# A change to a kernel

A Trainium2 kernel in Tile. Each change is traced through the code before it is run; then its result is given, and at the end why.

## The inputs

From the reference program:

~~~python
D_MODEL = 1024
BATCH = 1
SEQ = 256
DEPTH = 1
DEC_BATCH = 8
DEC_SEQ = 4
PAST_LEN = 256
PAGE_SIZE = 128
HEAD_DIM = 64
N_HEADS_SB = 8
N_HEADS_MOBA = 8
SB_WIDTH = N_HEADS_SB * HEAD_DIM
MOBA_WIDTH = N_HEADS_MOBA * HEAD_DIM
IN_WIDTH = 3 * SB_WIDTH + 3 * MOBA_WIDTH + 2 * D_MODEL
ROPE_DIM = HEAD_DIM // 4
ROPE_THETA = 500000.0
SB_Q_BLOCK = 128
MOBA_BLOCK = 256
MOBA_TOPK = 3
MOBA_Q_CHUNK = 16
N_GROUPS = 4
EXPERTS_PER_GROUP = 4
N_EXPERTS = N_GROUPS * EXPERTS_PER_GROUP
TOP_K_IN_GROUP = 2
D_EXPERT = 256
NORM_EPS = 1e-6
POOL_NUM = 5
POOL_DEN = 4
kernel_name = "stickbreak_moba_hiermoe_decode_step"
_drawn_inputs = setup_inputs
def setup_inputs(seed: int = 0) -> dict:
    key = jax.random.key(seed)
    ks = jax.random.split(key, 24)
    n_pages = PAST_LEN // PAGE_SIZE
    n_phys = (DEC_BATCH * n_pages * POOL_NUM) // POOL_DEN
    f32 = jnp.float32
    nrm = lambda k, shape, scale: jax.random.normal(k, shape, f32) * scale
    pool_shape = (DEPTH, n_phys, PAGE_SIZE, N_HEADS_SB, HEAD_DIM)
    pool_shape_m = (DEPTH, n_phys, PAGE_SIZE, N_HEADS_MOBA, HEAD_DIM)
    perm = jax.random.permutation(ks[6], n_phys)
    page_table = perm[:DEC_BATCH * n_pages].reshape(DEC_BATCH, n_pages).astype(jnp.int32)
    return {
        "x_prompt": nrm(ks[0], (BATCH, SEQ, D_MODEL), 1.0),
        "x_sample": nrm(ks[1], (DEC_BATCH, DEC_SEQ, D_MODEL), 1.0),
        "cache_sb_k": nrm(ks[2], pool_shape, 1.0),
        "cache_sb_v": nrm(ks[3], pool_shape, 1.0),
        "cache_moba_k": nrm(ks[4], pool_shape_m, 1.0),
        "cache_moba_v": nrm(ks[5], pool_shape_m, 1.0),
        "page_table": page_table,
        "g_mix": 1.0 + nrm(ks[7], (DEPTH, D_MODEL), 0.01),
        "w_in": nrm(ks[8], (DEPTH, D_MODEL, IN_WIDTH), D_MODEL ** -0.5),
        "w_proj_sb": nrm(ks[9], (DEPTH, SB_WIDTH, D_MODEL), SB_WIDTH ** -0.5),
        "w_proj_moba": nrm(ks[10], (DEPTH, MOBA_WIDTH, D_MODEL), MOBA_WIDTH ** -0.5),
        "w_out": nrm(ks[11], (DEPTH, D_MODEL, D_MODEL), D_MODEL ** -0.5),
        "g_ffn": 1.0 + nrm(ks[12], (DEPTH, D_MODEL), 0.01),
        "w_router_group": nrm(ks[13], (DEPTH, D_MODEL, N_GROUPS), D_MODEL ** -0.5),
        "b_router_group": nrm(ks[14], (DEPTH, N_GROUPS), 0.01),
        "w_router_expert": nrm(ks[15], (DEPTH, D_MODEL, N_EXPERTS), D_MODEL ** -0.5),
        "b_router_expert": nrm(ks[16], (DEPTH, N_EXPERTS), 0.01),
        "w_expert_gate": nrm(ks[17], (DEPTH, N_EXPERTS, D_MODEL, D_EXPERT), D_MODEL ** -0.5),
        "w_expert_up": nrm(ks[18], (DEPTH, N_EXPERTS, D_MODEL, D_EXPERT), D_MODEL ** -0.5),
        "w_expert_down": nrm(ks[19], (DEPTH, N_EXPERTS, D_EXPERT, D_MODEL), D_EXPERT ** -0.5),
        "g_final": 1.0 + nrm(ks[20], (D_MODEL,), 0.01),
    }
def setup_inputs(seed=0):
    import zlib
    import numpy as np
    out = dict(_drawn_inputs(seed))
    spreads = {}
    factors = {'b_router_expert': 6.313, 'g_final': 5.893}
    for name, (base, spread) in spreads.items():
        noise = np.random.default_rng([zlib.crc32(name.encode()), seed]).standard_normal(out[name].shape)
        drawn = base * np.exp(spread * noise) if base else spread * noise
        out[name] = __import__('jax').numpy.asarray(drawn.astype(out[name].dtype))
    for name, factor in factors.items():
        out[name] = (out[name] * factor).astype(out[name].dtype)
    return out
~~~

## The kernel

This version passes the check below. Parts that the changes do not touch are left out, as marked.

~~~python
from collections import deque
import numpy as np
import concourse.bass as bass
import concourse.tile as tile
from concourse import mybir
F32 = mybir.dt.float32
F32R = mybir.dt.float32r
BF16 = mybir.dt.bfloat16
I32 = mybir.dt.int32
AF = mybir.ActivationFunctionType
ALU = mybir.AluOpType
AX = mybir.AxisListType
PSUM = bass.MemoryType.PSUM
DRAM = bass.MemoryType.DRAM
D = 1024
NP_, NS = 256, 32
NT = NP_ + NS
NB, NQ = 8, 4
NH, HD = 8, 64
PAGE = 128
NPHYS = 20
NE, FE = 16, 256
CAP = 64
EPS = 1e-6
NEG = -1e30
TW = (128, 128, 32)
def const_blob():
    p = np.arange(128)
    cols = {}
    cols["ident"] = np.eye(128)
    cols["strict"] = np.where(p[None, :] < p[:, None], 0.0, NEG)
    cols["incl"] = np.where(p[None, :] <= p[:, None], 0.0, NEG)
    b, q = p // 32, p % 4
    c = np.arange(32)
    for g in range(2):
        same = (c[None, :] // 4) == (b[:, None] + 4 * g)
        cols[f"ns{g}"] = np.where(same & (c[None, :] % 4 < q[:, None]), 0.0, NEG)
        cols[f"ni{g}"] = np.where(same & (c[None, :] % 4 <= q[:, None]), 0.0, NEG)
    half = 8
    inv = np.float32(500000.0) ** (-np.arange(half, dtype=np.float32) / np.float32(half))
    for t in range(3):
        pos = (t * 128 + p if t < 2 else NP_ + p % 4).astype(np.float32)
        ang = (pos[:, None] * inv[None, :].astype(np.float32)).astype(np.float32)
        co, si = np.cos(ang), np.sin(ang)
        cols[f"rope{t}"] = np.concatenate([co, co, -si, si], axis=1)
    cols["mask8"] = (np.arange(8)[None, :] == (p[:, None] % 32) // 4)
    cols["sel"] = (np.arange(16)[None, :] == (b * 4 + q)[:, None])
    cols["tri"] = (p[:, None] < p[None, :])
    cols["tok"] = np.concatenate([np.stack([p, np.full(128, t), np.ones(128)], axis=1) for t in range(3)], axis=1)
    cols["pid2"] = p[:, None] % 64
    cols["io64"] = np.tile(1 + np.arange(64)[None, :], (128, 1))
    cols["g4"] = np.tile(np.arange(16)[None, :] // 4, (128, 1))
    cols["io16"] = np.tile(np.arange(16)[None, :], (128, 1))
    at, parts, off = {}, [], 0
    for k, v in cols.items():
        v = np.asarray(v, np.float32)
        at[k] = (off, off + v.shape[1])
        off += v.shape[1]
        parts.append(v)
    return np.ascontiguousarray(np.concatenate(parts, axis=1)), at
BLOB, AT = const_blob()
TC_ARGS = {"schedule_with_timeline_sim": True}
RINGS = (4, 2, 2)
class Driver:
    def __init__(self):
        self.now = 0.0
        self.dense = deque()
        self.streams = []
    def spawn(self, gen, delay=0.0):
        self.streams.append([self.now + delay, gen])
    def add(self, gen):
        self.dense.append(gen)
    def step_dense(self):
        while self.dense:
            try:
                self.now += next(self.dense[0])
                return True
            except StopIteration:
                self.dense.popleft()
        return False
    def run(self, drain_dense=True):
        while True:
            for st in self.streams:
                if st[0] <= self.now:
# ... lines 85 to 90 left out
                    break
            else:
                if not self.streams and not drain_dense:
                    return
# ... lines 95 to 99 left out
def build(tc, I, O):
    nc = tc.nc
    V = nc.vector
    mm = nc.tensor.matmul
    cst = tc.alloc_tile_pool(name="cst", bufs=1)
    wp = tc.alloc_tile_pool(name="wp", bufs=3)
    gx = tc.alloc_tile_pool(name="gx", bufs=1)
    gy = tc.alloc_tile_pool(name="gy", bufs=1)
    at = tc.alloc_tile_pool(name="at", bufs=1)
    ps = tc.alloc_tile_pool(name="ps", bufs=4, space=PSUM)
    dr = tc.alloc_tile_pool(name="dr", bufs=1, space=DRAM)
# ... lines 111 to 113 left out
    x2_d = dr.tile([NT, D + 4], F32, name="x2_d")
    NBUF = {"mm": 2, "at": 4, "ss": 1, "po": 1}
    def P(tag, name):
        return ps.tile([128, 512], F32, tag=tag, name=name, bufs=NBUF[tag])
    drv = Driver()
    xs = [at.tile([128, D], F32, tag="pg", name=f"xs{t}", bufs=5) for t in range(3)]
    blob = cst.tile([128, BLOB.shape[1]], F32, name="blob")
    gmix = cst.tile([128, 8], F32, name="gmix")
    ptb = cst.tile([128, 16], I32, name="ptb")
    nc.sync.dma_start(xs[0], I["x_prompt"][0:128, :])
    nc.scalar.dma_start(blob[:, 0:128], I["blob"][:, 0:128])
    nc.sync.dma_start(xs[1], I["x_prompt"][128:256, :])
    nc.scalar.dma_start(gmix, I["g_mix"].rearrange("(k p) -> p k", p=128))
    nc.sync.dma_start(xs[2][0:32], I["x_sample"])
    nc.scalar.dma_start(ptb, I["page_table"][None, :].broadcast_to([128, 16]))
    nc.scalar.dma_start(blob[:, 128:], I["blob"][:, 128:])
    def cc(name):
        a, b = AT[name]
        return blob[:, a:b]
    ident = cc("ident")
    bfc = cst.tile([128, 128 * 3 + 32 * 4], BF16, name="bfc")
# ... lines 135 to 138 left out
    rst1 = cst.tile([128, 128 + NT], F32, name="rst1")
    nc.gpsimd.memset(rst1, 1.0)
    nc.gpsimd.memset(rst1[:, 127:128], 0.0)
    rst, ones = rst1[:, 0:384], rst1[:, 128:128 + NT]
    epst = cst.tile([128, 1], F32, name="epst")
    V.memset(epst, EPS)
    st = cst.tile([128, 3, 4], F32, name="st")
    def rstd_of(ss, out, n):
        nc.scalar.activation(out, ss, AF.Ln, bias=epst[:n], scale=1.0 / D)
        nc.scalar.activation(out, out, AF.Exp, scale=-0.5)
    xT = gx.tile([128, 8, NT], F32, name="xT")
    xTh = gy.tile([128, 8, NT], F32R, tag="th", name="xTh")
    xTl = gy.tile([128, 8, NT], F32R, tag="tl", name="xTl")
    rb = cst.tile([128, NT], F32, name="rb")
    rb8 = cst.tile([128, NT], F32, name="rb8")
    xsrc = [xs[0], xs[1], xs[2][0:32]]
    raw_x = []
    for i in range(6):
        kk, t = divmod(i, 3)
        n = TW[t]
        cols = slice(t * 128, t * 128 + n)
        ks = slice(4 * kk, 4 * kk + 4)
        pt = P(("at", "at", "at", "at", "ss", "po")[i], f"xt{t}_{kk}")
        pv = pt[:, 0:4 * n].rearrange("p (k t) -> p k t", k=4)
        for k in range(4):
            nc.tensor.transpose(pv[:, k, :], xsrc[t][:, (4 * kk + k) * 128:(4 * kk + k + 1) * 128], ident[:n, :n])
        xg = at.tile([128, 4, 128], F32, tag="KT", name=f"xg{t}_{kk}", bufs=4)
        V.tensor_mul(xg[:, :, 0:n], pv, gmix[:, ks, None].broadcast_to([128, 4, n]))
        nc.scalar.copy(xTh[:, ks, cols], xg[:, :, 0:n])
        eng = nc.gpsimd if t == 0 else V
        eng.tensor_sub(xTl[:, ks, cols], xg[:, :, 0:n], xTh[:, ks, cols].bitcast(F32))
        raw_x.append((ks, cols, pv))
    pidx = cst.tile([128, NB], I32, name="pidx")
    for g in range(2):
        hs = slice(64 * g, 64 * g + 64)
        i = nc.gpsimd.tensor_scalar(pidx[hs], ptb[hs, g::2], float(PAGE // 2), cc("pid2")[hs], op0=ALU.mult, op1=ALU.add)
        tc.keep_in_program_order(i)
    tc.keep_in_program_order(nc.gpsimd.tensor_copy(bfc, blob[:, AT["ident"][0]:AT["ni1"][1]]))
    junk = at.tile([128, D], F32, tag="pg", name="junk", bufs=5)
    for t in range(3):
        n = TW[t]
        nc.scalar.activation(junk[:n], xsrc[t], AF.Square, accum_out=st[:n, t, 0:1])
        rstd_of(st[:n, t, 0:1], st[:n, t, 1:2], n)
    def bcast_rstd():
        pt = P("at", "rb")
        for t in range(3):
            n = TW[t]
            dg = at.tile([128, 128], F32, tag="t1", name=f"dg{t}", bufs=2)
            V.tensor_scalar_mul(dg[:n, 0:n], ident[:n, 0:n], st[:n, t, 1:2])
            mm(pt[:, t * 128:t * 128 + n], ones[:n, 0:128], dg[:n, 0:n], start=True, stop=True)
        nc.scalar.copy(rb, pt[:, 0:NT])
        V.tensor_scalar_mul(rb8, rb, 0.125)
    raws, ring_after = {}, {}
    def raw(key, src, shape=(8, 256)):
        if key not in raws:
            t = wp.tile([128, *shape], F32, tag="raw", name=f"raw{key}")
            if key == "i2":
                for hf in range(2):
                    nc.sync.dma_start(t[:, :, hf * 128:(hf + 1) * 128], src[:, :, hf * 128:(hf + 1) * 128])
            else:
                load = nc.sync.dma_start(t, src)
                if key in ring_after:
                    with tc.issue_after(load.ins):
                        ring_loads(ring_after[key])
            raws[key] = t
        return raws[key]
    def split(src, name, shape=(8, 128)):
        h = wp.tile([128, *shape], F32R, tag="wh", name=f"h{name}")
        nc.scalar.copy(h, src)
        l = wp.tile([128, *shape], F32R, tag="wl", name=f"l{name}")
        V.tensor_sub(l, src, h.bitcast(F32))
        return h, l
    def held(h, l, mh, ml, o):
        n = len(mh)
        for k in range(n):
            mm(o, h[:, k, :], mh[k], start=(k == 0), stop=False)
            mm(o, h[:, k, :], ml[k], start=False, stop=False)
            mm(o, l[:, k, :], mh[k], start=False, stop=(k == n - 1))
            yield 370.0
    def ks_of(t, n):
        return [t[:, k, :] for k in range(n)]
    w_in = I["w_in"].rearrange("(k p) c -> p k c", p=128)
    def g1(ct, fin):
        c = ct // 2
        r = raw(f"i{c}", w_in[:, :, c * 256:(c + 1) * 256])
        h, l = split(r[:, :, (ct % 2) * 128:(ct % 2) * 128 + 128], f"i{ct}")
        pt = P("mm", f"g{ct}")
        yield from held(h, l, ks_of(xTh, 8), ks_of(xTl, 8), pt[:, 0:NT])
        fin(pt[:, 0:NT])
    oT = [gy.tile([128, 4, NT], F32, name=f"oT{x}") for x in range(2)]
    gates = {}
    pad = []
    for i in range(3):
        t = at.tile([128, 384], F32, name=f"pad{i}")
        nc.gpsimd.memset(t[:, NT:384], 0.0)
        pad.append(t)
    npad = [0]
    S = [dict(), dict()]
    for x in range(2):
        S[x]["kT"] = at.tile([128, 4, NT], F32, tag="kT", name=f"kT{x}", bufs=2)
        S[x]["qT"] = at.tile([128, 4, NT], F32, tag="qT", name=f"qT{x}", bufs=2)
        S[x]["vn"] = at.tile([128, 3, 512], F32, tag="vn", name=f"vn{x}", bufs=2)
        S[x]["left"] = 12
    names = [("p_sbk", "p_sbv", "s_sbk", "s_sbv"), ("p_mk", "p_mv", "s_mk", "s_mv")]
    def store(dp, ds, j, nt):
        js = slice(j * 128, (j + 1) * 128)
        nc.sync.dma_start(O[dp].rearrange("(t p) c -> p t c", p=128)[:, :, js], nt[:, 0:2, :])
        nc.sync.dma_start(O[ds][:, js], nt[0:32, 2, :])
    def done(x):
        S[x]["left"] -= 1
        if S[x]["left"] == 0:
            drv.spawn(prompt_attn(x))
            start_sample(x)
    def start_sample(x):
        if S[x]["left"] or (x == 1 and "through" not in S[0]):
            return
        Qb = at.tile([128, 4, NB, NH, NQ], F32, tag="Qb", name=f"Qb{x}")
        nc.gpsimd.memset(Qb, 0.0)
        for j in range(4):
            for s in range(2):
                nc.gpsimd.tensor_copy(Qb[64 * s:64 * s + 64, j, :, 2 * j + s, :],
                                      S[x]["qT"][64 * s:64 * s + 64, j, 256:NT].rearrange("p (b q) -> p b q", q=NQ))
        S[x]["Qb"] = Qb
        drv.spawn(sample_attn(x), 2000)
    def to_nat(src, name):
        pt = P("at", f"nt{name}")
        pv = pt[:, 0:384].rearrange("p (t c) -> p t c", t=3)
        for t in range(3):
            nc.tensor.transpose(pv[:, t, :], src[:, t * 128:(t + 1) * 128], ident)
        return pv
    def k_plain(x, j):
        kT = S[x]["kT"]
        pt = P("at", f"ntk{x}{j}")
        pv = pt[:, 0:384].rearrange("p (t c) -> p t c", t=3)
        for t in range(3):
            nc.tensor.transpose(pv[:TW[t], t, :], kT[:, j, t * 128:t * 128 + TW[t]], ident)
        nt = at.tile([128, 3, 128], F32, tag="nat", name=f"nk{x}{j}", bufs=4)
        nc.any.tensor_copy(nt[:, 0:2, :], pv[:, 0:2, :])
        nc.any.tensor_copy(nt[0:32, 2, :], pv[0:32, 2, :])
        store(names[x][0], names[x][2], j, nt)
        done(x)
        yield 270.0, 0.0
    def v_plain(x, j, src):
        pv = to_nat(src, f"v{x}{j}")
        vn = S[x]["vn"][:, :, j * 128:(j + 1) * 128]
        nc.any.tensor_copy(vn, pv)
        store(names[x][1], names[x][3], j, vn)
        done(x)
        yield 330.0, 0.0
# ... lines 288 to 290 left out
    def roped(x, j, src, isq):
        pv = to_nat(src, f"r{isq}{j}")
        nt = at.tile([128, 3, 128], F32, tag="nat", name=f"nr{isq}{j}", bufs=4)
        nc.any.tensor_copy(nt, pv)
        v = nt.rearrange("p t (h d) -> p t h d", d=HD)
        a = at.tile([128, 3, 2, 16], F32, tag="ra", name=f"ra{isq}{j}", bufs=2)
        b = at.tile([128, 3, 2, 16], F32, tag="rb", name=f"rb{isq}{j}", bufs=2)
        G = nc.vector
# ... lines 299 to 315 left out
    def next_pad():
        npad[0] += 1
        return pad[npad[0] % 3]
    def fin_k0(j):
        def fin(o):
            V.tensor_mul(S[0]["kT"][:, j, :], o, rb)
            drv.spawn(k_plain(0, j), 1000)
        return fin
    def fin_q0(j):
        def fin(o):
            V.tensor_mul(S[0]["qT"][:, j, :], o, rb8)
            done(0)
        return fin
    def fin_v(x, j):
        def fin(o):
            t = next_pad()
            V.tensor_mul(t[:, 0:NT], o, rb)
            drv.spawn(v_plain(x, j, t), 1000)
        return fin
    def fin_r(x, j, isq):
        def fin(o):
            t = next_pad()
            V.tensor_mul(t[:, 0:NT], o, rb)
            drv.spawn(roped(x, j, t, isq), 1000)
        return fin
    def fin_g(i):
        def fin(o):
            g = gx.tile([128, NT], F32, tag="g", name=f"gate{i}", bufs=18)
            V.tensor_mul(g, o, rb)
            gates[i] = g
        return fin
    def soft_sb(sc, w, resets, name):
        t = at.tile([128, 384], F32, tag="t1", name=f"t1{name}", bufs=2)
        nc.scalar.activation(t[:, :w], sc, AF.Abs)
        nc.scalar.activation(t[:, :w], t[:, :w], AF.Exp, scale=-1.0)
        nc.scalar.activation(t[:, :w], t[:, :w], AF.Ln, bias=1.0)
        s = at.tile([128, 384], F32, tag="t2", name=f"t2{name}", bufs=3)
        V.scalar_tensor_tensor(s[:, :w], sc, 0.0, t[:, :w], op0=ALU.max, op1=ALU.add)
        V.tensor_tensor_scan(out=t[:, :w][:, ::-1], data0=resets[:, ::-1], data1=s[:, :w][:, ::-1],
                             initial=0.0, op0=ALU.mult, op1=ALU.add)
        V.tensor_sub(s[:, :w], sc, t[:, :w])
        nc.scalar.activation(s[:, :w], s[:, :w], AF.Exp)
        return s
    last_exp = {}
    def soft_mx(sc, segs, name):
        s = at.tile([128, 384], F32, tag="t2", name=f"p{name}", bufs=3)
        m = at.tile([128, 4], F32, tag="m", name=f"m{name}", bufs=4)
        for i, (a, b) in enumerate(segs):
            V.tensor_reduce(m[:, i:i + 1], sc[:, a:b], axis=AX.X, op=ALU.max, negate=True)
            last_exp[name[0] == "s"] = nc.scalar.activation(s[:, a:b], sc[:, a:b], AF.Exp, bias=m[:, i:i + 1],
                                                            accum_out=m[:, 2 + i:3 + i])
        ns = len(segs)
        V.reciprocal(m[:, 2:2 + ns], m[:, 2:2 + ns])
        for i, (a, b) in enumerate(segs):
            V.tensor_scalar_mul(s[:, a:b], s[:, a:b], m[:, 2 + i:3 + i])
        return s
    def prompt_attn(x):
# ... lines 373 to 376 left out
        def score(h):
            j, lo = h // 2, 64 * (h % 2)
            q, k = qT[lo:lo + 64, j, :], kT[lo:lo + 64, j, :]
            pt = P("at", f"sc{x}{h}")
            mm(pt[:, 0:128], q[:, 0:128], k[:, 0:128], start=True, stop=False)
            mm(pt[:, 0:128], identb, msk, start=False, stop=True)
            mm(pt[:, 128:384], q[:, 128:256], k[:, 0:256], start=True, stop=False)
            mm(pt[:, 256:384], identb, msk, start=False, stop=True)
            if x == 0:
                wgt[h] = soft_sb(pt[:, 0:384], 384, rst, f"{x}{h}")
            else:
                wgt[h] = soft_mx(pt, [(0, 128), (128, 384)], f"{x}{h}")
        t0 = {}
        for i in range(9):
# ... lines 391 to 404 left out
            aT = at.tile([128, 384], F32, tag="t3", name=f"aT{x}{h}", bufs=2)
# ... lines 406 to 414 left out
    def pages(src, b, name):
        t = at.tile([128, 1024], F32, tag="pg", name=name, bufs=5)
        nc.gpsimd.indirect_dma_start(out=t, out_offset=None, in_=src,
                                     in_offset=bass.IndirectOffsetOnAxis(ap=pidx[:, b:b + 1], axis=0),
                                     bounds_check=NPHYS * PAGE // 2 - 1, oob_is_err=False)
        return t.rearrange("p (c d) -> p c d", c=2)
    def sample_attn(x):
        ck, cv = (I["cache_sb_k"], I["cache_sb_v"]) if x == 0 else (I["cache_moba_k"], I["cache_moba_v"])
        kT, vn, Qb = S[x]["kT"], S[x]["vn"], S[x]["Qb"]
        for G in range(2):
            pt = P("ss", f"ss{x}{G}")
            for j in range(4):
                mm(pt[:, 256:NT], Qb[:, j, 4 * G:4 * G + 4, :, :].rearrange("p b h q -> p (b h q)"), kT[:, j, 256:NT],
                   start=(j == 0), stop=False)
            mm(pt[:, 256:NT], identb, newmask[x][G], start=False, stop=True)
            yield 500.0, 0.0
            KT = []
            for bb in range(4):
                b = 4 * G + bb
                kp = pages(ck, b, f"kp{x}{b}")
                kt = at.tile([128, 4, 256], F32, tag="KT", name=f"KT{x}{b}", bufs=4)
                for c in range(2):
                    pk = P("at", f"pk{x}{b}{c}")
                    pv = pk.rearrange("p (j t) -> p j t", j=4)
                    for j in range(4):
                        nc.tensor.transpose(pv[:, j, :], kp[:, c, j * 128:(j + 1) * 128], ident)
                    nc.any.tensor_copy(kt[:, :, c::2], pv)
                    yield 440.0, 700.0
                KT.append(kt)
            for j in range(4):
                for bb in range(4):
# ... lines 446 to 448 left out
            if x == 0:
                a = soft_sb(pt[:, 0:NT], NT, ones, f"s{x}{G}")
                yield 0.0, 4500.0
            else:
                a = soft_mx(pt, [(0, NT)], f"s{x}{G}")
                yield 0.0, 3000.0
# ... lines 455 to 458 left out
            aT = at.tile([128, 384], F32, tag="t3", name=f"aTs{x}{G}", bufs=2)
            nc.any.tensor_copy(aT[:, 0:256], pa[:, 0:256])
            nc.any.tensor_copy(aT[0:32, 256:384], pa[0:32, 256:384])
            yield 330.0, 1200.0
            po = P("at", f"pos{x}{G}")
            mm(po, aT[0:32, 256:384], vn[0:32, 2, :], start=True, stop=False)
            vps = [pages(cv, 4 * G + bb, f"vp{x}{G}{bb}") for bb in range(4)]
            for c in range(2):
# ... lines 467 to 469 left out
            om = at.tile([128, 512], F32, tag="om", name=f"om{x}{G}")
            V.tensor_mul(om.rearrange("p (h d) -> p h d", d=HD), po.rearrange("p (h d) -> p h d", d=HD),
                         cc("mask8")[:, :, None].broadcast_to([128, 8, HD]))
            yield 2700.0, 1200.0
            pd = P("at", f"pd{x}{G}")
            for j in range(4):
                mm(pd[:, j * 16:(j + 1) * 16], om[:, j * 128:(j + 1) * 128], cc("sel"), start=True, stop=True)
            nc.any.tensor_copy(oT[x][:, :, 256 + 16 * G:272 + 16 * G],
                               pd[:, 0:64].rearrange("p (j t) -> p j t", j=4))
            yield 430.0, 0.0
        if x == 0:
            S[0]["through"] = True
            start_sample(1)
    drv.add(g1(4, fin_k0(0)))
    for _ in range(8):
        drv.step_dense()
    bcast_rstd()
    for ks, cols, pv in raw_x:
        nc.any.tensor_copy(xT[:, ks, cols], pv)
    for j in range(1, 4):
        drv.add(g1(4 + j, fin_k0(j)))
    for j in range(4):
        drv.add(g1(8 + j, fin_v(0, j)))
    for j in range(4):
        drv.add(g1(j, fin_q0(j)))
# ... lines 495 to 504 left out
    gz = tc.alloc_tile_pool(name="gz", bufs=1)
    xm = tc.alloc_tile_pool(name="xm", bufs=1, side="right")
    x2 = xm.tile([128, 3, D + 4], F32, name="x2")
    V.memset(x2[:, :, D:], 0.0)
    sq = xm.tile([128, 3, 3], F32, name="sq")
    V.memset(sq, 1.0)
    junk2 = xm.tile([128, 512], F32, name="junk2")
    with tc.issue_after(last_exp[0].ins), tc.issue_after(last_exp[1].ins):
        for i in range(16):
            nc.scalar.activation(gates[i], gates[i], AF.Sigmoid)
        tc.keep_in_program_order(nc.scalar.preload_act_table_set("natural_log_exp_and_others"))
    oTh = [gz.tile([128, 4, NT], F32R, name="oTh0"), gy.tile([128, 4, NT], F32R, tag="th", name="oTh1")]
    oTl = [gz.tile([128, 4, NT], F32R, name="oTl0"), gy.tile([128, 4, NT], F32R, tag="tl", name="oTl1")]
    for x in range(2):
        nc.scalar.copy(oTh[x], oT[x])
        V.tensor_sub(oTl[x], oT[x], oTh[x].bitcast(F32))
    wpr = [I["w_proj_sb"].rearrange("(j p) c -> p j c", p=128), I["w_proj_moba"].rearrange("(j p) c -> p j c", p=128)]
    mh, ml = {}, {}
    def proj(x, c4):
        r = raw(f"p{x}{c4 // 2}", wpr[x][:, :, c4 // 2 * 512:c4 // 2 * 512 + 512], (4, 512))
        h, l = split(r[:, :, c4 % 2 * 256:c4 % 2 * 256 + 256], f"p{x}{c4}", (4, 256))
        for i in range(2):
            ct = 2 * c4 + i
            pt = P("mm", f"p{x}{ct}")
            cs = slice(i * 128, i * 128 + 128)
            yield from held(h[:, :, cs], l[:, :, cs], ks_of(oTh[x], 4), ks_of(oTl[x], 4), pt[:, 0:NT])
            if x == 0:
                V.tensor_mul(gates[ct], pt[:, 0:NT], gates[ct])
                continue
            V.tensor_mul(gates[8 + ct], pt[:, 0:NT], gates[8 + ct])
            V.tensor_add(gates[ct], gates[ct], gates[8 + ct])
            mh[ct] = gx.tile([128, NT], F32R, tag="g", name=f"mh{ct}", bufs=18)
            nc.scalar.copy(mh[ct], gates[ct])
            ml[ct] = gx.tile([128, NT], F32R, tag="g", name=f"ml{ct}", bufs=18)
            V.tensor_sub(ml[ct], gates[ct], mh[ct].bitcast(F32))
    wr = xm.tile([128, 8, 24], F32, name="wr")
    nc.gpsimd.memset(wr, 0.0)
    nc.sync.dma_start(wr[:, :, 0:4], I["w_router_group"].rearrange("(k p) c -> p k c", p=128))
    nc.sync.dma_start(wr[:, :, 8:24], I["w_router_expert"].rearrange("(k p) c -> p k c", p=128))
    gffn = xm.tile([128, 8], F32, name="gffn")
    nc.sync.dma_start(gffn, I["g_ffn"].rearrange("(k p) -> p k", p=128))
    V.tensor_mul(wr, wr, gffn[:, :, None].broadcast_to([128, 8, 24]))
    br = xm.tile([128, 24], F32, name="br")
# ... lines 548 to 550 left out
    gpk = xm.tile([128, 8], F32, name="gpk")
# ... lines 552 to 554 left out
    trib = xm.tile([128, 128], BF16, name="trib")
    nc.gpsimd.tensor_copy(trib, cc("tri"))
    onesb = xm.tile([128, 128], BF16, name="onesb")
    nc.gpsimd.memset(onesb, 1.0)
    tokb = xm.tile([128, 3, 3], BF16, name="tokb")
    nc.gpsimd.tensor_copy(tokb, cc("tok").rearrange("p (t c) -> p t c", c=3))
    def outp(dt):
        c = dt // 2
        r = raw(f"o{c}", w_out[:, :, c * 256:(c + 1) * 256])
        h, l = split(r[:, :, (dt % 2) * 128:(dt % 2) * 128 + 128], f"o{dt}")
        pt = P("mm", f"o{dt}")
        o = pt[:, 0:NT]
        yield from held(h, l, mh, ml, o)
        xt = xm.tile([128, NT], F32, tag="xt", name=f"xt{dt}", bufs=3)
        V.tensor_add(xt, o, xT[:, dt, :])
        drv.spawn(back(dt, xt), 900)
    SQ = {3: (0, 512), 6: (512, 896), 7: (896, 1024)}
    def rows_out(cs):
        nc.sync.dma_start(x2_d[0:NP_, cs].rearrange("(t p) c -> p t c", p=128), x2[:, 0:2, cs])
        nc.sync.dma_start(x2_d[NP_:NT, cs], x2[0:32, 2, cs])
    def back(dt, xt):
# ... lines 576 to 581 left out
        ds = slice(dt * 128, (dt + 1) * 128)
        nc.any.tensor_copy(x2[:, 0:2, ds], pb[:, 0:256].rearrange("p (t c) -> p t c", t=2))
        nc.any.tensor_copy(x2[0:32, 2, ds], pb[0:32, 256:384])
        if dt in SQ:
            i = list(SQ).index(dt)
            a, b = SQ[dt]
            for t in range(3):
                n = TW[t]
                nc.scalar.activation(junk2[:n, 0:b - a], x2[:n, t, a:b], AF.Square, accum_out=sq[:n, t, i:i + 1])
        if dt == 3:
            rows_out(slice(0, 512))
        yield 700.0, 0.0
    rings = [tc.alloc_tile_pool(name="ring0", bufs=RINGS[0], side="right")]
    W = [[None, None, None] for _ in range(8)]
    def slot_tile(i, shape, name):
        i %= sum(RINGS)
        r = 0
        while i >= RINGS[r]:
            i -= RINGS[r]
            r += 1
        return rings[r].tile(shape, F32, tag="w", name=name)
    def ring_load():
        for i in range(24):
            pr, part = divmod(i, 3)
            if part < 2:
                e = 2 * pr + part
                t = slot_tile(i, [128, 8, 512], f"gu{e}")
                srcs = [(t[:, :, 0:256], I["w_expert_gate"][e].rearrange("(p k) f -> p k f", k=8)),
                        (t[:, :, 256:512], I["w_expert_up"][e].rearrange("(p k) f -> p k f", k=8))]
            else:
                t = slot_tile(i, [128, 2, 2, D], f"wd{pr}")
                srcs = [(t[:, u], I["w_expert_down"][2 * pr + u].rearrange("(p k) d -> p k d", k=2)) for u in range(2)]
            W[pr][part] = t
            for dst, src in srcs:
                yield dst, src
    loads = ring_load()
    def ring_loads(n, eng=nc.sync):
        for _ in range(n):
            dst, src = next(loads)
            eng.dma_start(dst, src)
    ring_after.update({"p00": 2, "p01": 2, "p10": 2, "p11": 2, "o0": 1, "o1": 1, "o2": 1, "o3": 1})
    for x in range(2):
# ... lines 624 to 628 left out
    rings.append(tc.alloc_tile_pool(name="ring1", bufs=RINGS[1], side="right"))
# ... lines 630 to 634 left out
    wk = tc.alloc_tile_pool(name="wk", bufs=1)
    rings.append(tc.alloc_tile_pool(name="ring2", bufs=RINGS[2], side="right"))
    rp = tc.alloc_tile_pool(name="rp", bufs=1)
    ioi = rp.tile([128, 384], I32, name="ioi")
    nc.gpsimd.iota(ioi, pattern=[[1, 384]], base=0, channel_multiplier=0)
    io384 = wk.tile([128, 384], F32, name="io384")
    nc.gpsimd.tensor_copy(io384, ioi)
    xes = [wk.tile([128, D + 4], F32, name=f"xe{i}") for i in range(2)]
    for i in range(2):
        nc.gpsimd.memset(xes[i], 0.0)
    ssum = rp.tile([128, 3], F32, name="ssum")
    V.tensor_reduce(ssum, sq, axis=AX.X, op=ALU.add)
    rstd_of(ssum, x2[:, :, D], 128)
    rows_out(slice(512, D + 4))
    lg = rp.tile([128, 3, 24], F32, name="lg")
    V.memset(lg, 0.0)
    posm = rp.tile([128, 3, 16], F32, name="posm")
    V.memset(posm, 0.0)
    for t in range(3):
        n = TW[t]
        V.scalar_tensor_tensor(lg[:n, t, :], lgp[:n, t * 24:(t + 1) * 24], x2[:n, t, D:D + 1], br[:n],
                               op0=ALU.mult, op1=ALU.add)
    def s3(name, *dims, dt=F32):
        return rp.tile([128, 3, *dims], dt, name=name)
# ... lines 659 to 672 left out
    OH = [s3("OH0", 16), s3("OH1", 16)]
# ... lines 674 to 679 left out
    for t in range(3):
        n = TW[t]
        o = pt[:n, t * 16:(t + 1) * 16]
        for u in range(t):
            mm(o, onesb[:TW[u], :n], OHs[:TW[u], u, :], start=(u == 0), stop=False)
        mm(o, trib[:n, :n], OHs[:n, t, :], start=(t == 0), stop=True)
    o = pt[:, 48:64]
    for t in range(3):
        mm(o, onesb[:TW[t], :], OHs[:TW[t], t, :], start=(t == 0), stop=(t == 2))
    for t in range(3):
        n = TW[t]
        V.scalar_tensor_tensor(posm[:n, t, :], pt[:n, t * 16:(t + 1) * 16], 1.0, OHs[:n, t, :], op0=ALU.add, op1=ALU.mult)
    def fetch(pr):
        nfet[0] = nc.gpsimd.indirect_dma_start(out=xes[pr % 2], out_offset=None, in_=x2_d[:, :],
                                            in_offset=bass.IndirectOffsetOnAxis(ap=inv[:, pr:pr + 1], axis=0),
                                            bounds_check=NT - 1, oob_is_err=False)
    nfet = [None]
    BIG = 65536.0
    onehot = [rp.tile([128, 16, CAP], BF16, name=f"oneh{t}") for t in range(3)]
    inv = wk.tile([128, 8], I32, name="inv")
    invf = wk.tile([128, 8], F32, name="invf")
    i1 = rp.tile([128, 8], F32, name="i1")
    pi = P("at", "inv")
    piv = pi[:, 0:24].rearrange("p (r c) -> p r c", c=3)
    for (e0, e1) in ((0, 4), (4, 16)):
        for t in range(3):
            n = TW[t]
            i = V.tensor_tensor(onehot[t][:n, e0:e1, :], posm[:n, t, e0:e1, None].broadcast_to([n, e1 - e0, CAP]),
                            cc("io64")[:n, None, :].broadcast_to([n, e1 - e0, CAP]), op=ALU.is_equal)
            if e0:
                tc.keep_in_program_order(i)
        for pr in range(e0 // 2, e1 // 2):
            for t in range(3):
                n = TW[t]
                mm(piv[:, pr, :], onehot[t][:n, 2 * pr:2 * pr + 2, :].rearrange("p e s -> p (e s)"), tokb[:n, t, :],
                   start=(t == 0), stop=(t == 2))
        rs = slice(e0 // 2, e1 // 2)
        V.tensor_scalar(i1[:, rs], piv[:, rs, 1], 128.0, BIG, op0=ALU.mult, op1=ALU.add)
        V.scalar_tensor_tensor(i1[:, rs], piv[:, rs, 2], -BIG, i1[:, rs], op0=ALU.mult, op1=ALU.add)
        V.tensor_add(inv[:, rs], piv[:, rs, 0], i1[:, rs])
        V.tensor_add(invf[:, rs], piv[:, rs, 0], i1[:, rs])
        if e0 == 0:
            fetch(0)
            fetch(1)
            with tc.issue_after(nfet[0].ins):
                gfb = wk.tile([128, D], F32, name="gfb")
                nc.gpsimd.dma_start(gfb, I["g_final"][None, :].broadcast_to([128, D]))
                ring_loads(2 * RINGS[2], nc.gpsimd)
    def bc(ap, *dims):
        return ap.broadcast_to([128, 3, *dims])
    ge, gs, ee, es, w2 = s3("ge", 4), s3("gs"), s3("ee", 2), s3("es"), s3("w2", 2)
    V.tensor_tensor(ge, lg[:, :, 0:4], bc(gv[:, :, 0:1], 4), op=ALU.subtract)
    nc.scalar.activation(ge, ge, AF.Exp)
    V.tensor_reduce(gs, ge, axis=AX.X, op=ALU.add)
# ... lines 734 to 737 left out
    V.tensor_reduce(s4, e4, axis=AX.X, op=ALU.add)
# ... lines 739 to 743 left out
    V.tensor_reduce(es, ee, axis=AX.X, op=ALU.add)
# ... lines 745 to 759 left out
    for pr in range(8):
        for t in range(3):
            n = TW[t]
            mm(pwv[:, pr, :], onehot[t][:n, 2 * pr:2 * pr + 2, :].rearrange("p e s -> p (e s)"),
               cw3[:n, t, 2 * pr:2 * pr + 2, :].rearrange("p e c -> p (e c)"), start=(t == 0), stop=(t == 2))
    wsl = wk.tile([128, 8], F32, name="wsl")
    for i in range(2):
        V.tensor_reduce(wsl[64 * i:64 * i + 64, :], pwv[64 * i:64 * i + 64, :, 3 * i:3 * i + 3], axis=AX.X, op=ALU.add)
    mxc = rp.tile([128, 1], F32, name="mxc")
    V.tensor_reduce(mxc, pt[:, 48:64], axis=AX.X, op=ALU.max)
    mxi = rp.tile([128, 1], I32, name="mxi")
# ... lines 771 to 774 left out
    cw_d = dr.tile([128, 3, NE], F32, name="cw_d")
    cnt = nc.values_load(mxi[0:1, 0:1], min_val=0, max_val=NT)
    with tc.If(cnt > CAP):
        ov = tc.alloc_tile_pool(name="ov", bufs=1)
        nc.sync.dma_start(cw_d, cw)
        xnT = ov.tile([128, 8, NT], F32, name="xnT")
        for t in range(3):
            n = TW[t]
            xo = ov.tile([128, D], F32, name=f"xo{t}", tag="xo")
            V.tensor_scalar_mul(xo[:n], x2[:n, t, 0:D], x2[:n, t, D:D + 1])
            xv = xo[:n].rearrange("t (p k) -> t k p", k=8)
            for k in range(8):
                pt = P("at", f"ox{t}{k}")
                nc.tensor.transpose(pt[:, 0:n], xv[:, k, :], ident[:n, :n])
                V.tensor_scalar_mul(xnT[:, k, t * 128:t * 128 + n], pt[:, 0:n], gpk[:, k:k + 1])
        with tc.For_i(0, NE, 1) as e:
            cwe = ov.tile([128, 3], F32, name="cwe")
            nc.sync.dma_start(cwe, cw_d[:, :, bass.ds(e, 1)].rearrange("p t o -> p (t o)"))
            for fk in range(2):
                fs = slice(fk * 128, (fk + 1) * 128)
                wgt = ov.tile([128, 8, 128], F32, name=f"owg{fk}", tag="owg")
                nc.sync.dma_start(wgt, I["w_expert_gate"][bass.ds(e, 1)].rearrange("o (p k) f -> p (o k) f", k=8)[:, :, fs])
                wut = ov.tile([128, 8, 128], F32, name=f"owu{fk}", tag="owu")
                nc.sync.dma_start(wut, I["w_expert_up"][bass.ds(e, 1)].rearrange("o (p k) f -> p (o k) f", k=8)[:, :, fs])
                wdt = ov.tile([128, D], F32, name=f"owd{fk}", tag="owd")
                nc.sync.dma_start(wdt, I["w_expert_down"][bass.ds(e, 1)].rearrange("o f d -> (o f) d")[fs, :])
                for t in range(3):
                    n = TW[t]
                    pg, pu = P("mm", f"opg{fk}{t}"), P("mm", f"opu{fk}{t}")
                    for k in range(8):
                        xx = xnT[:, k, t * 128:t * 128 + n]
                        mm(pg[:n, 0:128], xx, wgt[:, k, :], start=(k == 0), stop=(k == 7))
                        mm(pu[:n, 0:128], xx, wut[:, k, :], start=(k == 0), stop=(k == 7))
                    hh = ov.tile([128, 128], F32, name=f"ohh{fk}{t}", tag="ohh")
                    nc.scalar.activation(hh[:n], pg[:n, 0:128], AF.Silu)
                    V.scalar_tensor_tensor(hh[:n], hh[:n], cwe[:n, t:t + 1], pu[:n, 0:128], op0=ALU.mult, op1=ALU.mult)
                    ph = P("at", f"oph{fk}{t}")
                    nc.tensor.transpose(ph[:, 0:n], hh[:n], ident[:n, :n])
                    hT = ov.tile([128, 128], F32, name=f"ohT{fk}{t}", tag="ohT")
                    V.tensor_copy(hT[:, 0:n], ph[:, 0:n])
                    for c in range(2):
                        pd = P("mm", f"opd{fk}{t}{c}")
                        mm(pd[:n], hT[:, 0:n], wdt[:, c * 512:(c + 1) * 512], start=True, stop=True)
                        V.tensor_add(x2[:n, t, c * 512:(c + 1) * 512], x2[:n, t, c * 512:(c + 1) * 512], pd[:n])
        ov.release()
    rp.release()
    mo = tc.alloc_tile_pool(name="mo", bufs=1)
    ring_loads(48 - 2 * sum(RINGS))
    xeTs, rsl = {}, {}
    def turn(pr):
        xeT = mo.tile([128, 8, 128], F32, tag="xeT", name=f"xeT{pr}", bufs=2)
        xv = xes[pr % 2][:, 0:D].rearrange("t (p k) -> t k p", k=8)
        rsl[pr] = mo.tile([128, 1], F32, tag="rsl", name=f"rsl{pr}", bufs=3)
        V.tensor_copy(rsl[pr], xes[pr % 2][:, D:D + 1])
        for kk in range(2):
            pt = P("at", f"xe{pr}{kk}")
            pv = pt.rearrange("p (k t) -> p k t", k=4)
            for k in range(4):
                nc.tensor.transpose(pv[:, k, :], xv[:, 4 * kk + k, :], ident)
            ks = slice(4 * kk, 4 * kk + 4)
            V.tensor_mul(xeT[:, ks, :], pv, gpk[:, ks, None].broadcast_to([128, 4, 128]))
        xeTs[pr] = xeT
    def up(pr):
        gu = W[pr]
        pt = P("mm", f"gu{pr}")
        for k in range(8):
            for i in range(2):
                mm(pt[64 * i:64 * i + 64, :], xeTs[pr][:, k, 64 * i:64 * i + 64], gu[i][:, k, :],
                   start=(k == 0), stop=(k == 7))
            if k == 3 and pr < 7:
                if pr < 6:
                    fetch(pr + 2)
                turn(pr + 1)
            yield 920.0
        h = mo.tile([128, 256], F32, tag="h", name=f"h{pr}", bufs=2)
        nc.scalar.activation(h, pt[:, 0:256], AF.Silu, scale=rsl[pr])
        V.scalar_tensor_tensor(h, pt[:, 256:512], rsl[pr], h, op0=ALU.mult, op1=ALU.mult)
        drv.spawn(down(pr, h), 1500)
    def down(pr, h):
# ... lines 854 to 858 left out
        hT = mo.tile([128, 2, 128], F32, tag="hT", name=f"hT{pr}", bufs=2)
        nc.any.tensor_copy(hT, ph[:, 0:256].rearrange("p (k t) -> p k t", k=2))
        PT = mo.tile([128, 384], F32R, tag="PT", name=f"PT{pr}", bufs=2)
        V.tensor_scalar(PT, io384, invf[:, pr:pr + 1], None, op0=ALU.is_equal)
        yield 220.0, 700.0
        ys = []
        for c in range(2):
            pd = P("at", f"pd{pr}{c}")
            for k in range(2):
                for i in range(2):
                    mm(pd[64 * i:64 * i + 64, :], hT[:, k, 64 * i:64 * i + 64], wd[:, i, k, c * 512:(c + 1) * 512],
                       start=(k == 0), stop=(k == 1))
            yh = mo.tile([128, 512], F32R, tag="yh", name=f"yh{pr}{c}", bufs=4)
            nc.scalar.activation(yh, pd, AF.Copy, scale=wsl[:, pr:pr + 1])
            yl = mo.tile([128, 512], F32R, tag="yl", name=f"yl{pr}{c}", bufs=4)
            V.scalar_tensor_tensor(yl, pd, wsl[:, pr:pr + 1], yh.bitcast(F32), op0=ALU.mult, op1=ALU.subtract)
            ys.append((yh, yl))
            yield 1850.0, 0.0
        yield 0.0, 1200.0
        for t in range(3):
            n = TW[t]
            for c in range(2):
                pq = P("at", f"pq{pr}{t}{c}")
                mm(pq, PT[:, t * 128:(t + 1) * 128], ys[c][0], start=True, stop=False)
                mm(pq, PT[:, t * 128:(t + 1) * 128], ys[c][1], start=False, stop=True)
                cs = slice(c * 512, (c + 1) * 512)
                V.tensor_add(x2[:n, t, cs], x2[:n, t, cs], pq[:n])
                yield 430.0, 300.0
    turn(0)
    for pr in range(8):
# ... lines 889 to 891 left out
    for t in range(3):
        n = TW[t]
        junk = mo.tile([128, D], F32, tag="xeT", name=f"fj{t}", bufs=2)
        nc.scalar.activation(junk[:n], x2[:n, t, 0:D], AF.Square, accum_out=st[:n, t, 2:3])
        rstd_of(st[:n, t, 2:3], st[:n, t, 3:4], n)
        yo = x2[:n, t, 0:D]
        V.scalar_tensor_tensor(yo, yo, st[:n, t, 3:4], gfb[:n], op0=ALU.mult, op1=ALU.mult)
        nc.sync.dma_start(O["y_prompt"][t * 128:(t + 1) * 128, :] if t < 2 else O["y_sample"], yo)
    order.__exit__(None, None, None)
    mo.release()
    wk.release()
    for r in reversed(rings):
        r.release()
# ... lines 905 to 908 left out
_IN_SHAPES = {
# ... lines 910 to 917 left out
_OUT_SHAPES = [
# ... lines 919 to 924 left out
def kernel(**inputs):
# ... lines 926 to 928 left out
    arrays, I, O = {}, {}, {}
# ... lines 930 to 932 left out
    for name, a in arrays.items():
        I[name[3:]] = nc.dram_tensor(name, a.shape, mybir.dt.from_np(a.dtype), kind="ExternalInput").ap()
    for name, shape, _ in _OUT_SHAPES:
        O[name] = nc.dram_tensor(f"out_{name}", shape, F32, kind="ExternalOutput").ap()
# ... lines 937 to 941 left out
~~~

## The check

Each version is built for the chip and then run in the instruction-level simulator with its race detector on. The run must end, and the outputs must be finite and agree with the reference within bounds. A version can fail by a data race, a semaphore race, a deadlock, NaN or inf, wrong values, a read of memory that it has not written, or a refusal by the build. The simulator fills memory that was never written with NaN and refuses most reads of bytes that still belong to an earlier tile. Tile gives a tile its slot at its first write; tiles of one tag take their slots in the order in which the code first writes them, while other ready work may be reordered; a deadlock over slots is found when the kernel is built.

## Change 1, to the kernel above

~~~diff
--- before.py
+++ after.py
@@ -1,4 +1,5 @@
 from collections import deque
+from contextlib import nullcontext
 import numpy as np
 import concourse.bass as bass
 import concourse.tile as tile
@@ -61,6 +62,7 @@
 BLOB, AT = const_blob()
 TC_ARGS = {"schedule_with_timeline_sim": True}
 RINGS = (4, 2, 2)
+NXE = 3
 class Driver:
     def __init__(self):
         self.now = 0.0
@@ -152,7 +154,7 @@
     rb = cst.tile([128, NT], F32, name="rb")
     rb8 = cst.tile([128, NT], F32, name="rb8")
     xsrc = [xs[0], xs[1], xs[2][0:32]]
-    raw_x = []
+    raw_x, lastx = [], [None, None]
     for i in range(6):
         kk, t = divmod(i, 3)
         n = TW[t]
@@ -164,9 +166,9 @@
             nc.tensor.transpose(pv[:, k, :], xsrc[t][:, (4 * kk + k) * 128:(4 * kk + k + 1) * 128], ident[:n, :n])
         xg = at.tile([128, 4, 128], F32, tag="KT", name=f"xg{t}_{kk}", bufs=4)
         V.tensor_mul(xg[:, :, 0:n], pv, gmix[:, ks, None].broadcast_to([128, 4, n]))
-        nc.scalar.copy(xTh[:, ks, cols], xg[:, :, 0:n])
+        lastx[0] = nc.scalar.copy(xTh[:, ks, cols], xg[:, :, 0:n])
         eng = nc.gpsimd if t == 0 else V
-        eng.tensor_sub(xTl[:, ks, cols], xg[:, :, 0:n], xTh[:, ks, cols].bitcast(F32))
+        lastx[1] = eng.tensor_sub(xTl[:, ks, cols], xg[:, :, 0:n], xTh[:, ks, cols].bitcast(F32))
         raw_x.append((ks, cols, pv))
     pidx = cst.tile([128, NB], I32, name="pidx")
     for g in range(2):
@@ -221,7 +223,9 @@
     def g1(ct, fin):
         c = ct // 2
         r = raw(f"i{c}", w_in[:, :, c * 256:(c + 1) * 256])
-        h, l = split(r[:, :, (ct % 2) * 128:(ct % 2) * 128 + 128], f"i{ct}")
+        with tc.issue_after(lastx[0].ins) if ct == 5 else nullcontext():
+            with tc.issue_after(lastx[1].ins) if ct == 5 else nullcontext():
+                h, l = split(r[:, :, (ct % 2) * 128:(ct % 2) * 128 + 128], f"i{ct}")
         pt = P("mm", f"g{ct}")
         yield from held(h, l, ks_of(xTh, 8), ks_of(xTl, 8), pt[:, 0:NT])
         fin(pt[:, 0:NT])
@@ -484,8 +488,9 @@
     for _ in range(8):
         drv.step_dense()
     bcast_rstd()
-    for ks, cols, pv in raw_x:
-        nc.any.tensor_copy(xT[:, ks, cols], pv)
+    with tc.issue_after(lastx[1].ins):
+        for ks, cols, pv in raw_x:
+            V.tensor_copy(xT[:, ks, cols], pv)
     for j in range(1, 4):
         drv.add(g1(4 + j, fin_k0(j)))
     for j in range(4):
@@ -639,8 +644,8 @@
     nc.gpsimd.iota(ioi, pattern=[[1, 384]], base=0, channel_multiplier=0)
     io384 = wk.tile([128, 384], F32, name="io384")
     nc.gpsimd.tensor_copy(io384, ioi)
-    xes = [wk.tile([128, D + 4], F32, name=f"xe{i}") for i in range(2)]
-    for i in range(2):
+    xes = [wk.tile([128, D + 4], F32, name=f"xe{i}") for i in range(NXE)]
+    for i in range(NXE):
         nc.gpsimd.memset(xes[i], 0.0)
     ssum = rp.tile([128, 3], F32, name="ssum")
     V.tensor_reduce(ssum, sq, axis=AX.X, op=ALU.add)
@@ -690,7 +695,7 @@
         n = TW[t]
         V.scalar_tensor_tensor(posm[:n, t, :], pt[:n, t * 16:(t + 1) * 16], 1.0, OHs[:n, t, :], op0=ALU.add, op1=ALU.mult)
     def fetch(pr):
-        nfet[0] = nc.gpsimd.indirect_dma_start(out=xes[pr % 2], out_offset=None, in_=x2_d[:, :],
+        nfet[0] = nc.gpsimd.indirect_dma_start(out=xes[pr % NXE], out_offset=None, in_=x2_d[:, :],
                                             in_offset=bass.IndirectOffsetOnAxis(ap=inv[:, pr:pr + 1], axis=0),
                                             bounds_check=NT - 1, oob_is_err=False)
     nfet = [None]
@@ -719,8 +724,8 @@
         V.tensor_add(inv[:, rs], piv[:, rs, 0], i1[:, rs])
         V.tensor_add(invf[:, rs], piv[:, rs, 0], i1[:, rs])
         if e0 == 0:
-            fetch(0)
-            fetch(1)
+            for pr in range(NXE):
+                fetch(pr)
             with tc.issue_after(nfet[0].ins):
                 gfb = wk.tile([128, D], F32, name="gfb")
                 nc.gpsimd.dma_start(gfb, I["g_final"][None, :].broadcast_to([128, D]))
@@ -780,7 +785,7 @@
         xnT = ov.tile([128, 8, NT], F32, name="xnT")
         for t in range(3):
             n = TW[t]
-            xo = ov.tile([128, D], F32, name=f"xo{t}", tag="xo")
+            xo = ov.tile([128, D], F32, name=f"xo{t}", tag="owg")
             V.tensor_scalar_mul(xo[:n], x2[:n, t, 0:D], x2[:n, t, D:D + 1])
             xv = xo[:n].rearrange("t (p k) -> t k p", k=8)
             for k in range(8):
@@ -796,8 +801,7 @@
                 nc.sync.dma_start(wgt, I["w_expert_gate"][bass.ds(e, 1)].rearrange("o (p k) f -> p (o k) f", k=8)[:, :, fs])
                 wut = ov.tile([128, 8, 128], F32, name=f"owu{fk}", tag="owu")
                 nc.sync.dma_start(wut, I["w_expert_up"][bass.ds(e, 1)].rearrange("o (p k) f -> p (o k) f", k=8)[:, :, fs])
-                wdt = ov.tile([128, D], F32, name=f"owd{fk}", tag="owd")
-                nc.sync.dma_start(wdt, I["w_expert_down"][bass.ds(e, 1)].rearrange("o f d -> (o f) d")[fs, :])
+                hTs = []
                 for t in range(3):
                     n = TW[t]
                     pg, pu = P("mm", f"opg{fk}{t}"), P("mm", f"opu{fk}{t}")
@@ -810,12 +814,18 @@
                     V.scalar_tensor_tensor(hh[:n], hh[:n], cwe[:n, t:t + 1], pu[:n, 0:128], op0=ALU.mult, op1=ALU.mult)
                     ph = P("at", f"oph{fk}{t}")
                     nc.tensor.transpose(ph[:, 0:n], hh[:n], ident[:n, :n])
-                    hT = ov.tile([128, 128], F32, name=f"ohT{fk}{t}", tag="ohT")
+                    hT = ov.tile([128, 128], F32, name=f"ohT{fk}{t}", tag=f"ohT{t}")
                     V.tensor_copy(hT[:, 0:n], ph[:, 0:n])
-                    for c in range(2):
+                    hTs.append(hT)
+                for c in range(2):
+                    cs = slice(c * 512, (c + 1) * 512)
+                    wdt = ov.tile([128, 512], F32, name=f"owd{fk}{c}", tag="owd")
+                    nc.sync.dma_start(wdt, I["w_expert_down"][bass.ds(e, 1)].rearrange("o f d -> (o f) d")[fs, cs])
+                    for t in range(3):
+                        n = TW[t]
                         pd = P("mm", f"opd{fk}{t}{c}")
-                        mm(pd[:n], hT[:, 0:n], wdt[:, c * 512:(c + 1) * 512], start=True, stop=True)
-                        V.tensor_add(x2[:n, t, c * 512:(c + 1) * 512], x2[:n, t, c * 512:(c + 1) * 512], pd[:n])
+                        mm(pd[:n], hTs[t][:, 0:n], wdt, start=True, stop=True)
+                        V.tensor_add(x2[:n, t, cs], x2[:n, t, cs], pd[:n])
         ov.release()
     rp.release()
     mo = tc.alloc_tile_pool(name="mo", bufs=1)
@@ -823,9 +833,9 @@
     xeTs, rsl = {}, {}
     def turn(pr):
         xeT = mo.tile([128, 8, 128], F32, tag="xeT", name=f"xeT{pr}", bufs=2)
-        xv = xes[pr % 2][:, 0:D].rearrange("t (p k) -> t k p", k=8)
+        xv = xes[pr % NXE][:, 0:D].rearrange("t (p k) -> t k p", k=8)
         rsl[pr] = mo.tile([128, 1], F32, tag="rsl", name=f"rsl{pr}", bufs=3)
-        V.tensor_copy(rsl[pr], xes[pr % 2][:, D:D + 1])
+        V.tensor_copy(rsl[pr], xes[pr % NXE][:, D:D + 1])
         for kk in range(2):
             pt = P("at", f"xe{pr}{kk}")
             pv = pt.rearrange("p (k t) -> p k t", k=4)
@@ -837,13 +847,13 @@
     def up(pr):
         gu = W[pr]
         pt = P("mm", f"gu{pr}")
+        if pr + NXE < 8:
+            fetch(pr + NXE)
         for k in range(8):
             for i in range(2):
                 mm(pt[64 * i:64 * i + 64, :], xeTs[pr][:, k, 64 * i:64 * i + 64], gu[i][:, k, :],
                    start=(k == 0), stop=(k == 7))
             if k == 3 and pr < 7:
-                if pr < 6:
-                    fetch(pr + 2)
                 turn(pr + 1)
             yield 920.0
         h = mo.tile([128, 256], F32, tag="h", name=f"h{pr}", bufs=2)
~~~

### Trace

1. The diff, in order.
 - Import `nullcontext`, constant `NXE = 3`.
 - `lastx` records the last ScalarE copy into `xTh` and the last subtraction into `xTl`.
 - `g1`, for `ct == 5` only, wraps `split` (tags "wh", "wl") in two `issue_after` blocks.
 - Six copies of `pv` (PSUM tags at/ss/po) into `xT` move from `nc.any` to VectorE, under `issue_after`.
 - `xes` grows from two tiles of [128, 1028] F32 to three; the memsets follow.
 - `fetch` and `turn` index `pr % NXE`.
 - The block under `e0 == 0` issues `fetch(0)`, `fetch(1)`, `fetch(2)`.
 - Overflow branch: `xo` uses tag "owg", `ohT` gets one tag per t, `wdt` is halved to [128, 512] and loaded per c.
 - `up` fetches `pr + NXE` before its matmuls instead of `pr + 2` at k == 3.

2. Ordering edges. The last trip is i = 5, so t = 2 and `eng` is V: `lastx[0]` is on ScalarE and `lastx[1]` on VectorE. In `split`, `nc.scalar.copy` meets the first edge and `V.tensor_sub` the second. Can an edge point forward? Both targets are traced in the i loop, before `drv.add(g1(4, ...))` runs, and `g1(5)` comes later still. The edges only order issue on one engine; the data waits come from tile accesses. No cycle there.

3. `V.tensor_copy(xT[:, ks, cols], pv)`. The Trainium skill's PSUM page lets VectorE read PSUM, and the output is F32 in SBUF, so the operands are legal. Could the slots lock? Tag "at" has 4 banks: i = 0..3 hold them, and `P("at", "rb")` is the fifth. Its first matmul needs one of these four released, which needs that tile's `xT` copy, coded afterwards. That copy needs only its transposes and `lastx[1]`; neither depends on `rb`. On VectorE, `V.tensor_scalar_mul(rb8, rb, 0.125)` is coded before the copies but is not ready until `rb` exists, while the copies are ready, and ready work may be reordered. The printed lines form no dependency cycle.

4. Buffers in steady state. `turn(0)` reads xes[0]; `up(0)` begins with `fetch(3)`, which writes xes[0] after those reads in code order, so the tile dependency holds it back. At k == 3, `turn(1)` reads xes[1]. Middle: `up(2)` issues `fetch(5)` into xes[2], after `turn(2)` was coded at k == 3 of `up(1)`. Last: `up(4)` issues `fetch(7)` into xes[1], after `turn(4)`; `up(5)` has 5 + 3 = 8 and issues none. `turn(7)` in `up(6)` reads xes[1]. So every pr from 3 to 7 is fetched once, and `rsl[pr]` is copied out before its buffer is overwritten. All of `inv` is written by then. The parts of `down` that are left out cannot be checked for a read of `xes`.

5. The first fetches. Question: who writes the index column that `fetch(2)` reads? The indices come from `ap=inv[:, pr:pr + 1]`. The loop header remains `for (e0, e1) in ((0, 4), (4, 16))`.
 First trip: e0 = 0, e1 = 4, so `range(e0 // 2, e1 // 2)` is pr 0, 1, and `rs = slice(0, 2)`. `V.tensor_add(inv[:, rs], piv[:, rs, 0], i1[:, rs])` writes columns 0 and 1 only. Then `for pr in range(NXE): fetch(pr)` reads columns 0, 1 and 2.
 Second trip: `rs = slice(2, 8)` writes columns 2..7, after `fetch(2)` in the program.

6. Could another line fill column 2 first? `inv = wk.tile([128, 8], I32, name="inv")` is created just before the loop, and every line from there to the fetches is printed. There is no memset of `inv`; `invf` is a separate tile. `piv` and `i1` for pair 2 are not computed in the first trip either. The inner name `pr` reused by the loop makes no difference.

7. Could dependency tracking place the second trip's write before the read? The read comes earlier in program order, so the later write becomes a write-after-read: it waits for `fetch(2)`. There is no earlier writer of column 2 for the fetch to wait on. On every schedule the DMA therefore takes its 128 offsets from bytes that `inv` never received. They are either fill or the contents of an earlier tile at that address; the pool is allocated late, after earlier tiles may have used the space.

8. Would `bounds_check=NT - 1, oob_is_err=False` make it harmless? It only discards rows whose index is too large; the index is still read. If it were tolerated, xes[2] would keep its zeros or gather wrong rows, and no later `fetch(2)` exists, since `up` starts at pair 3. Pair 2 (experts 4 and 5) would then lose its tokens, giving wrong values. The read of the unwritten column comes before either consequence.

9. Overflow branch. `xo` is 1024 × 4 = 4096 B and `wgt` 8 × 128 × 4 = 4096 B, so the shared tag does not grow; the three `xo` are finished by the transposes before `wgt` loads. The three `ohT` live under tags ohT0..2 until both c halves have read them. `wdt` [128, 512] matches `[fs, cs]`, and pd[:n] is n × 512, one bank. Each output half still gets one addition per fk.

10. Space. `xes` adds 4112 B. In `ov`: "xo" gone −4096, "owd" −2048, two more `ohT` +1024, a net of −5120 B. While `rp` and `ov` are both held, the sum is 1008 B smaller than before. After `rp` goes, `mo` holds about 31 KiB beside the extra 4112 B; the full total cannot be formed from the printed lines, but `rp` with `ov` took a comparable or larger span.

11. Weighing. The edges, buffer rotation and overflow rewrite close. What remains is certain on every schedule: `fetch(2)` reads `inv[:, 2:3]` before its only writer. The forecast is a read of unwritten or stale bytes, with wrong values as the fallback if the index read is tolerated.

Verdict before the run: it reads memory that it has not written, or goes out of bounds (chance of passing: 3 in 100).

### Result

The version read memory that it had not written, or went out of bounds.

~~~text
RuntimeError: Attempt to read data for sbuf tensor inv_3449 (id: 406) accessed memory that's potentially conflicting with
  - rawo2_3178 (line 196, 
~~~

## Trying a fix

Step 5 found this: `inv_3449` is the index tile whose column 2 `fetch(2)` reads unwritten. The conflicting bytes are those of `rawo2_3178`, to which line 196 belongs, as step 7 allowed. The first trip must therefore write `NXE` columns, so its boundary becomes `2 * NXE`.

~~~diff
--- before.py
+++ after.py
@@ -707,5 +707,5 @@
     pi = P("at", "inv")
     piv = pi[:, 0:24].rearrange("p (r c) -> p r c", c=3)
-    for (e0, e1) in ((0, 4), (4, 16)):
+    for (e0, e1) in ((0, 2 * NXE), (2 * NXE, 16)):
         for t in range(3):
             n = TW[t]
~~~

The first trip now covers experts 0 to 5 and writes columns 0 to 2 of `inv` before the three fetches; the second writes columns 3 to 7. No tile grows, and the build has already placed every tile. The remaining risk is a fault in the new buffer rotation or the overflow branch that the early stop hid, or a left-out reader of `xes`. That risk looks small. Chance of passing: 89 in 100.

The patched version passed the check.

The run confirms that writing `2 * NXE` experts' columns first closes the read, and that no hidden fault stops this check; the patched version was not run on a chip. The patch cures the fault and keeps the whole change. It adds one wait: `fetch(0)` and `fetch(1)` now also wait for column 2, since one instruction writes columns 0 to 2. By the code, a separate trip for experts 4 and 5, with the third fetch after it, would avoid that wait; that form was not run.

## Why change 1 failed

The rule that decides the case comes from the check's text: a version can fail by a read of memory that it has not written, and the simulator refuses most reads of bytes that still belong to an earlier tile. Before the change, two early fetches matched the two columns of the first trip, and pair 2 was fetched in `up(0)`, after both trips.

By the code a chip would be harmed too (not run): leftover bits serve as row indices, `bounds_check=NT - 1` drops only those out of range, and no later line fetches pair 2 again, so experts 4 and 5 get wrong or zero rows.

The trace in hindsight. The forecast was right. Step 5 decided it: `range(NXE)` against `slice(0, 2)`; steps 6 and 7 closed the other writers and orders. Recounted: refetches run for pairs 3 to 7; the `ov` net of −5120 B and the 1008 B difference hold as tile sizes before padding.

Step 4, "All of `inv` is written by then", holds for the fetches in `up`; it does not cover pair 2, which step 5 supplied. Step 3 rested on reordering of ready work, and step 10 on a guess about `rp` with `ov`. The patched version keeps the copies, the edges, the three `xes` and the overflow rewrite, which settles for this check that they build, and that no fault in what the run executed shows. The result does not say whether the branch under `tc.If(cnt > CAP)` ran, so step 9 rests on the code alone.

To carry over. When a prefetch is deepened, compare the new number of early fetches with the number of index columns already computed at that point, and not only with the number of destination buffers.
